# A change to a kernel

A Trainium2 kernel in raw Bass. Each change is traced through the code before it is run; then its result is given, and at the end why.

## The inputs

From the reference program:

~~~python
D_MODEL = 2048
BATCH = 1
SEQ = 256
DEPTH = 1
CTX_LEN = 256
GRID_W = 64
MIX_W = 2 * D_MODEL
SSD_W = MIX_W // 2
SSD_HEADS = 32
SSD_HEAD_DIM = SSD_W // SSD_HEADS
SSD_GROUPS = 8
SSD_STATE = 128
SSD_CHUNK = 128
CONV_W = 5
MLP_W = MIX_W - SSD_W
MLP_GROUPS = 16
MLP_GROUP_DIM = MLP_W // MLP_GROUPS
MLP_CHUNK = 128
GN = SSD_GROUPS * SSD_STATE
XBC_W = SSD_W + 2 * GN
DT_W = 2 * SSD_HEADS
IN_W = XBC_W + DT_W + SSD_W + 3 * MLP_W
EPS = 1e-6
DEPTH_2 = 2
N_EVEN = (DEPTH_2 + 1) // 2
N_ODD = DEPTH_2 // 2
A_HEAD_DIM = 64
A_HEADS = D_MODEL // 128
A_KV_HEADS = A_HEADS // 8
A_WIDTH = A_HEADS * A_HEAD_DIM
A_KV_WIDTH = A_KV_HEADS * A_HEAD_DIM
WINDOW = 128
A_BLOCK = 128
ROPE_THETA = 10000.0
B_HEAD_DIM = 128
B_HEADS = (D_MODEL // 2) // B_HEAD_DIM
B_WIDTH = B_HEADS * B_HEAD_DIM
B_CHUNK = 16
LB_FLOOR = 1e-30
C_HEAD_DIM = 128
C_HEADS = D_MODEL // C_HEAD_DIM
C_WIDTH = C_HEADS * C_HEAD_DIM
C_BLOCK = 128
EVEN_IN = sum(EVEN_SPLITS)
EVEN_MIX = A_WIDTH + B_WIDTH
def setup_inputs(seed=0):
    out = dict(first_inputs(seed))
    for name, value in second_inputs(seed + 1).items():
        if name != "x":
            out[name + "_2"] = value
    return out
def setup_inputs(seed=0):
    import zlib
    import numpy as np
    out = dict(_drawn_inputs(seed))
    spreads = {}
    factors = {'ctx': 4.622,
     'c_ctx': 4.426,
     'b_ada': 4.169,
     'g_post': 3.173,
     'conv_b': 8.0,
     'd_skip': 5.058,
     'g_ssd': 4.526,
     'g_v': 8.0,
     'b_s': 5.33,
     'g_mlp': 4.696,
     'ln_even_2': 4.652,
     'q_norm_a_2': 8.0,
     'k_norm_a_2': 8.0,
     'sinks_a_2': 7.825,
     'g_norm_b_2': 7.903,
     'ln_odd_2': 5.619}
    for name, (base, spread) in spreads.items():
        noise = np.random.default_rng([zlib.crc32(name.encode()), seed]).standard_normal(out[name].shape)
        drawn = base * np.exp(spread * noise) if base else spread * noise
        out[name] = __import__('jax').numpy.asarray(drawn.astype(out[name].dtype))
    for name, factor in factors.items():
        out[name] = (out[name] * factor).astype(out[name].dtype)
    return out
~~~

## The kernel

This version passes the check below. Parts that the changes do not touch are left out, as marked.

~~~python
import numpy as np
import concourse.bass as bass
from concourse import mybir
from contextlib import ExitStack
F32 = mybir.dt.float32
F32R = mybir.dt.float32r
ALU = mybir.AluOpType
ACT = mybir.ActivationFunctionType
AX = mybir.AxisListType
P = 128
D = 2048
KT = D // P
SEQ = 256
NT = SEQ // P
EPS = 1e-6
NCOL = 512
# ... lines 17 to 43 left out
VEC = {}
# ... lines 45 to 49 left out
CONST = [("ident", 128), ("le", 128), ("lt", 128), ("ge", 128), ("gt", 128), ("one", 128),
# ... lines 51 to 104 left out
GATE_BEAT = [-13, -11, -9, -7, -3] + [19 + (19 * n) // 13 for n in range(27)]
O1_ORDER = [(0, 1), (1, 1), (0, 0), (1, 0), (2, 1), (3, 1), (2, 0), (3, 0)]
O1_LAST = {r: n for n, (r, g) in enumerate(O1_ORDER) if not g}
GSUM_BEAT = [GATE_BEAT[8 * q + 7] for q in range(4)]
# ... lines 109 to 141 left out
def two_blocks_kernel(nc, ins, out):
    chunk0, c = {}, 0
    before, told = {}, {}
# ... lines 145 to 165 left out
    def at(name, kb, shape, dt=F32):
        t = nc.alloc_sbuf_tensor_at(name, shape, dt, offset=base + int(kb * 1024))
        return t
# ... lines 169 to 177 left out
    CON = at("con", kb, [P, NCONST]); kb += NCONST * 4 / 1024
    VT = at("vec_t", kb, [P, 4, P]); kb += 2
    BCS = at("bc_small", kb, [P, 160]); kb += 0.625
    kb += 0.5
    MOD = at("mod", kb, [P, 6, KT]); kb += 0.375
# ... lines 183 to 185 left out
    ACS = at("acs", kb, [P, 3, NT, 64]); kb += 1.5
# ... lines 187 to 189 left out
    con = lambda n, r=P: CON[0:r, CAT[n]:CAT[n] + dict(CONST)[n]]
    vec = lambda n, k, w=1: VT[:, VEC[n][0], VEC[n][1] + k:VEC[n][1] + k + w]
# ... lines 192 to 211 left out
    AW = at("dt_tmp", 120, [P, 4, 4, 64])
    A2 = at("dt_a", 126, [P, NT, 64])
    DTC = at("dt_cols", 124, [P, 2 * SEQ])
    V = at("v", 64, [P, NT, D])
    T = at("t", 96, [P, NT, D])
    WST = at("w_sT", 160, [P, MLP_G, P])
# ... lines 218 to 224 stand in the diff
    MM = at("m", 178.5, [P, 2, NT, SEQ])
    YT = at("y_tmp", 182.5, [P, NT, 256])
    SG = at("gate_tmp", 184.5, [P, NT, NCOL])
    GHI = at("g_hi", 112, [P, KT, SEQ], F32R)
    GLO = at("g_lo", 128, [P, KT, SEQ], F32R)
    X1 = at("x1", 144, [P, NT, D])
    O = at("o", 64, [P, NT, D])
    XR = at("x_again", 96, [P, NT, D])
    GG = at("gate_bc", 160, [P, D])
# ... lines 234 to 276 left out
    OC = at("oc", 96, [P, NT, D])
# ... lines 278 to 283 left out
    ACC = [nc.alloc_psum_tensor(f"acc{b}", [P, 512], F32) for b in range(4)]
    SB = [nc.alloc_psum_tensor(f"side{b}", [P, 512], F32) for b in range(4)]
    ctx = ExitStack()
    with ctx:
        def sem(name):
            return ctx.enter_context(nc.semaphore(name))
# ... lines 290 to 296 stand in the diff
        acc_done = [sem(f"acc_done{b}") for b in range(3)]
        acc_free = [sem(f"acc_free{b}") for b in range(4)]
        vec_ok, ada_done, ada_ok, mod_ok = sem("vec_ok"), sem("ada_done"), sem("ada_ok"), sem("mod_ok")
        pair_ok, zero_ok = sem("ident_pair_ok"), sem("zero_ok")
        h_ok = sem("h_ok")
        xt_in = gate_in + [x_in]
        act_seq, dve_seq = sem("act_seq"), sem("dve_seq")
        dtc_ok, dt_turned = sem("dtc_ok"), sem("dt_turned")
        z_ok, conv_ok, silu_ok, t_done, t_free = sem("z_ok"), sem("conv_ok"), sem("silu_ok"), sem("t_done"), sem("t_free")
        dtr_ok, dte_ok, dtl_ok, a_ok, cums_done, cums_ok = sem("dtr_ok"), sem("dte_ok"), sem("dtl_ok"), sem("a_ok"), sem("cums_done"), sem("cums_ok")
        xw_ok, st_done, st_free, bg_ok = sem("xw_ok"), sem("st_done"), sem("st_free"), sem("bg_ok")
        ws_in, gv_in = sem("ws_in"), sem("gv_in")
        v_ok, vstd_ok, vn_ok, sg_done, sg_ok = (sem(n) for n in ("v_ok", "vstd_ok", "vn_ok", "sg_done", "sg_ok"))
        gb_ok, yd_ok, cb_done, cbs_ok, yo_done, yo_used, masked, e_ok, m_ok, y_done, y_ok = (sem(n) for n in (
            "gb_ok", "yd_ok", "cb_done", "cbs_ok", "yo_done", "yo_used", "masked", "e_ok", "m_ok", "y_done", "y_ok"))
        t_ok, gate_ok, gate_free, tsq_ok, tstd_ok, tn_ok, h_turned, h_hi, h_lo = (sem(n) for n in (
            "t_ok", "gate_ok", "gate_free", "tsq_ok", "tstd_ok", "tn_ok", "h_turned", "h_hi", "h_lo"))
        yg_ok, ysq_ok, ystd_ok, yn_ok = (sem(n) for n in (
            "yg_ok", "ysq_ok", "ystd_ok", "yn_ok"))
        gg_done, gg_ok, osq_ok, o_ok, ostd_ok, x_ok = (sem(n) for n in (
            "gg_done", "gg_ok", "osq_ok", "o_ok", "ostd_ok", "x_ok"))
        nsq_ok, nrt_ok, rstd_ok = sem("norm_squares_ok"), sem("norm_root_ok"), sem("rstd_ok")
        rb_done, fs_ok = sem("rstd_rows_done"), sem("feat_scaled_ok")
        nb_in, hm_in, lb_sem, sig_ok, ki_ok, bq_ok = (sem(n) for n in (
            "nb_in", "hm_in", "lb_sem", "sig_ok", "ki_ok", "bq_ok"))
        wl_ok, at_done, at_ok, bi_ok = (sem(n) for n in (
            "wl_ok", "at_done", "at_ok", "bi_ok"))
        aq_ok, asq_ok, arms_ok, rope_ok, aq_turned, qt_ok = (sem(n) for n in (
            "aq_ok", "asq_ok", "arms_ok", "rope_ok", "aq_turned", "qt_ok"))
        sc_done, side_free, ms_ok, pe_ok, pt_done, pt_ok, pv_done, ya_ok = (sem(n) for n in (
            "sc_done", "side_free", "ms_ok", "p_exp_ok", "pt_done", "pt_ok", "pv_done", "ya_ok"))
        ob_done, obc_ok, obr_ok, y2_turned, y2_hi, yb_ok = (sem(n) for n in (
            "ob_done", "obc_ok", "obr_ok", "y2_turned", "y2_hi", "yb_ok"))
        y2_lo, aw_ok = sem("y2_lo"), sem("aw_ok")
        qk_ok, cv_ok, n3_ok, z_done, ab_ok, spm_ok, sum_done, w3_ok, oc_done, oc_ok = (sem(n) for n in (
            "qk_ok", "cv_ok", "n3_ok", "z_done", "ab_ok", "spm_ok", "sum_done", "w3_ok", "oc_done", "oc_ok"))
        zm_ok = sem("zm_ok")
        stored = sem("stored")
        rows_in = [sem(f"rows_in{x}") for x in range(2)]
# ... lines 336 to 356 left out
        dram = {n: ins[n] for n in ins}
        acs_dram = nc.dram_tensor("acs_scratch", (2, HEADS, SEQ), F32, kind="Internal").ap()
        w_of = {
            "w_in": dram["w_in"][0], "w_out": dram["w_out"][0], "w_in_even_2": dram["w_in_even_2"][0],
            "w_out_even_2": dram["w_out_even_2"][0], "w_in_odd_2": dram["w_in_odd_2"][0],
            "w_out_odd_2": dram["w_out_odd_2"][0],
        }
        w_of = {n: w.rearrange("(t p) n -> p t n", p=P) for n, w in w_of.items()}
        def split_steps(eng, one, ph, c, j, mid, evict, last=False, before_evict=3, start=3):
            n, nn = ncol_of[ph], next_ncol(ph, j)
            for u in range(3, UPC):
                if u >= start:
                    one(c, u, n)
                if u in mid:
                    mid[u]()
            for u in range(before_evict):
                if not last:
                    one(c + 1, u, nn)
                if UPC + u in mid:
                    mid[UPC + u]()
            evict()
        @block.sync
        def _(sp):
            sp.dma_start(CON[:, 0:P], dram["const_a"][:, 0:P]).then_inc(con_in, 16)
            for i in range(4):
                sp.dma_start(XT[:, i // 2, i % 2 * 8:i % 2 * 8 + 8, :].rearrange("p k t -> p (k t)"), dram["x_cols"][i]).then_inc(xt_in[i], 16)
            for kind, e, u in LOADS:
                if kind == "ada":
# ... lines 385 to 387 left out
                    sp.dma_start(ada_raw(n).rearrange("p j h n -> p (j h n)"), dram["ada_units"][n]).then_inc(ada_in[ada_slot(n)], 16)
                else:
# ... lines 390 to 392 left out
                    sp.dma_start(RAW[:, u % 4, :, 0:n], dram[name][u // 2]).then_inc(raw_in[u % 4], 16)
# ... lines 394 to 418 left out
            sp.dma_start(WST[:].rearrange("p g q -> p (g q)"), dram["w_s_cols"]).then_inc(ws_in, 16)
            sp.wait_ge(st_done, 8)
            sp.dma_start(GV[:], dram["g_v"][0].partition_broadcast(P)).then_inc(gv_in, 16)
# ... lines 422 to 425 left out
            def gate_load(b):
                for n in range(32):
                    if GATE_BEAT[n] == b:
                        if n == 0:
                            sp.wait_ge(y_ok, 8)
                        if n >= 3:
                            sp.wait_ge(gate_used, n - 2)
                        sp.dma_start(GS[:, n % 3].rearrange("p k n -> p (k n)"), dram["gate_units"][n]).then_inc(gate_in[n % 3], 16)
            for j in range(4):
                load("S", chunk0["S"] + j, 0, "w_in", off + j * NCOL, NCOL, side=lambda u: gate_load(8 * (j - 4) + u))
            cO = chunk0["O1"]
            for j, (r, g) in enumerate(O1_ORDER):
                if j == 4:
                    sp.wait_ge(h_turned, 8)
                    sp.dma_start(XR[:], dram["x"][0].rearrange("(t p) d -> p t d", p=P)).then_inc(x_in, 16)
                load("O1", cO + j, 0, "w_out", r * NCOL, NCOL, kt0=KT * g, side=lambda u: gate_load(8 * j + u))
            load("BF0", chunk0["BF0"], 0, "w_in_even_2", 3328, NCOL)
            for name, at_, n in (("q_norm_a_2", 0, 64), ("k_norm_a_2", 64, 64), ("sinks_a_2", 128, 16)):
                sp.dma_start(NB[:, at_:at_ + n], dram[name][0].partition_broadcast(P)).then_inc(nb_in, 16)
            sp.dma_start(GNC[:], dram["g_norm_b_2"].rearrange("o p -> p o")).then_inc(nb_in, 16)
            sp.wait_ge(x_ok, 8)
            sp.dma_start(HM[:], dram["const_b"].rearrange("p (l q) -> p l q", l=8)).then_inc(hm_in, 16)
# ... lines 448 to 471 left out
        def _(pe):
# ... lines 473 to 560 left out
            def ada(e, v):
                n = AW4 * e + v
                if v == 0 and e:
                    pe.wait_ge(mod_ok, e)
# ... lines 565 to 572 left out
                    o = nc.tensor.transpose(SB[3][:, k * P:(k + 1) * P], ADR[:, e % 2, k * P:(k + 1) * P], con("ident"))
# ... lines 574 to 586 left out
                    o = nc.tensor.matmul(ACC[1][:, x * P:(x + 1) * P], STAT[:, 12 + x:13 + x].to_broadcast([P, P]), con("ident"),
                                         start=True, stop=True)
# ... lines 589 to 612 left out
                    o = nc.tensor.transpose(SB[cb][:, t * P:(t + 1) * P], CV[:, cb, ZX + t * P:ZX + (t + 1) * P], con("ident"))
# ... lines 614 to 619 left out
                    o = nc.tensor.transpose(SB[cb][:, t * P:(t + 1) * P], v, con("ident"))
# ... lines 621 to 630 left out
            def cums():
# ... lines 632 to 644 left out
                for d, t, m0, m1 in ((0, 0, "le", None), (0, 1, "one", "le"), (1, 0, "ge", "one"), (1, 1, None, "ge")):
                    terms = [(m, s) for s, m in ((0, m0), (1, m1)) if m]
                    for x, (m, s) in enumerate(terms):
                        o = nc.tensor.matmul(SB[3][0:64, d * 256 + t * P:d * 256 + (t + 1) * P],
                                             A2[:, s], con(m),
                                             start=x == 0, stop=x == len(terms) - 1)
                o.then_inc(cums_done, 1)
            def turn_dt():
                pe.wait_ge(bc_in, 64)
                pe.wait_ge(dtc_ok, 1)
                pe.wait_ge(mod_ok, 8)
# ... lines 656 to 708 left out
            def ssd_y(g, r):
                pe.wait_ge(m_ok, g * 4 + r + 1)
                if g and r == 0:
                    pe.wait_ge(y_ok, g)
# ... lines 713 to 723 left out
            cV, cU, cM, cS, cO = (chunk0[n] for n in ("V", "U", "M", "S", "O1"))
# ... lines 725 to 729 left out
            chunk("U", cU + 1, 1, hooks={1: lambda: [mix(x) for x in range(4, 8)]})
            chunk("U", cU + 2, 2, hooks=ssd_hooks(0))
            chunk("U", cU + 3, 3, hooks=ssd_hooks(1))
            for i in range(2):
                chunk("M", i * 2 + cM, 0, i=i, hooks=ssd_hooks(i * 2 + 2))
# ... lines 735 to 754 stand in the diff
                if x >= 4:
                    pe.wait_ge(h_lo, 16 * k0 + 2 * (x - 3))
                else:
                    pe.wait_ge(prior[0], prior[1])
                for k in range(2):
                    for t in range(NT):
                        kt = 2 * x + k
                        o = nc.tensor.transpose(SB[b][:, k * SEQ + t * P:k * SEQ + (t + 1) * P], src[:, t, kt * P:(kt + 1) * P], con("ident"))
                o.then_inc(h_turned, 1)
            def gate_beats(j):
# ... lines 765 to 772 stand in the diff
            hk = {u: (lambda u=u: turn_half(T, tn_ok, 2, u + 1, 0, (y_ok, 8))) for u in range(7)}
            chunk("S", cS + 3, 3, hooks=hk)
            pe.wait_ge(h_lo, 16)
            for j, (r, g) in enumerate(O1_ORDER):
                hk = gate_beats(j)
                if j == 1:
# ... lines 779 to 781 left out
                chunk("O1", cO + j, j, kt0=KT * g, first=bool(g), last=not g, pair=r % 2, hooks=hk, split=j == 7)
            def turn_head(L, x):
                turn_half(X1, x_ok, 8 + 2 * (x // 2) + 2 if L else X1_DONE[x // 2], x, L + 2, ((gg_ok, 4), (y2_lo, 16))[L])
            def head_chunk(L, ph, c, turns):
                def ahead(u):
                    for x in turns.get(u, ()):
# ... lines 788 to 790 left out
            def rstd_rows(L):
                pe.wait_ge(rstd_ok, L + 1)
                pe.wait_ge(h_lo, 16 * (L + 3))
                for t in range(NT):
                    o = nc.tensor.matmul(SB[3][:, t * P:(t + 1) * P], ST3[:, 12 + t:13 + t].to_broadcast([P, P]), con("ident"),
                                         start=True, stop=True)
                o.then_inc(rb_done, 1)
            def att_level(hb, l):
# ... lines 799 to 808 left out
                for h in range(4):
                    if l == 8:
                        o = nc.tensor.matmul(SB[2 * (n % 2)][:, h * P:(h + 1) * P], KI[:, hb, h, 0:P],
                                             QD[:, hb, h, P:], start=True, stop=True)
                        continue
                    for k in range(NT):
                        sl = slice(k * P, (k + 1) * P)
# ... lines 816 to 827 left out
            def turn_q(n):
# ... lines 829 to 833 left out
                for y in range(2):
                    for t in range(NT):
                        pair = 2 * (n - (n > 2)) + y
                        src = KD[:, t, y].rearrange("p c e -> p (c e)") if n == 2 else AQ[:, t, pair * P:(pair + 1) * P]
                        o = nc.tensor.transpose(SB[n % 4][:, y * SEQ + t * P:y * SEQ + (t + 1) * P], src, con("ident"))
# ... lines 839 to 844 left out
            def scores(i):
                banks = [side_bank(SIDE_USER["scores", 2 * i + y]) for y in range(2)]
                for y in range(2):
                    r = slice(64 * y, 64 * y + 64)
                    nc.tensor.matmul(banks[y][:, 0:P], QT[r, i, 0:P], KTT[r, i // 4, P:], start=True, stop=True,
                                     tile_position=(64 * y, 0))
                for y in range(2):
                    r = slice(64 * y, 64 * y + 64)
                    nc.tensor.matmul(banks[y][:, P:384], QT[r, i, P:], KTT[r, i // 4, :], start=True, stop=True,
                                     tile_position=(64 * y, 0)).then_inc(sc_done, 1)
            def turn_p(h):
# ... lines 856 to 858 left out
                for k in range(3):
                    o = nc.tensor.transpose(SB[2 + h % 2][:, k * P:(k + 1) * P], PA[:, h % 4, k * P:(k + 1) * P], con("ident"))
# ... lines 861 to 995 left out
        def _(act):
            seq = Seq(act, act_seq)
            def hi(c, u, n):
# ... lines 999 to 1001 left out
                act.copy(WHI[:, u % 4, :, 0:n], RAW[:, u % 4, :, 0:n]).then_inc(hi_ready, 1)
            act.dma_start(VT[:, 0, 0:32], dram["vecs"][:, 0:32]).then_inc(con_in, 16)
# ... lines 1004 to 1006 left out
            act.copy(SC[:, :, 0:2], VT[:, 0, 0:32].rearrange("p (s k) -> p k s", s=2)).then_inc(sc_ok, 1)
# ... lines 1008 to 1015 left out
            def x_rows_out():
                act.wait_ge(xrow_done, 1)
                act.copy(RBX[:].rearrange("p a t -> p (a t)"), ACC[1][:]).then_inc(xrow_ok, 1)
            def modulate(kt):
                act.wait_ge(xr_ok, kt + 1)
                act.wait_ge(mod_ok, kt // 2 + 1)
                if kt >= 2:
                    act.wait_ge(h_ok, kt - 1)
                for dst in (HF[:, kt % 2, :].rearrange("p (a t) -> p a t", a=2), HHI[:, :, kt, :]):
                    for a in range(2):
                        o = act.activation(dst[:, a], XT[:, a, kt, :], ACT.Identity, scale=MOD[:, a, kt:kt + 1],
                                           bias=MOD[:, 2 + a, kt:kt + 1])
                o.then_inc(hh_ok, 1)
            def z_out(z, bank):
                act.copy(grid(z)[:, :, 2:2 + GRID_W], rows(bank))
                act.copy(z[:, ZX + 2:ZX + 2 + SEQ], bank[:, SEQ:]).then_inc(z_ok, 1)
            def evict_pair():
# ... lines 1033 to 1035 left out
                act.copy(DTC[:], SB[0][:]).then_inc(dtc_ok, 1)
# ... lines 1037 to 1046 left out
            def evict_feat(n, ph, j):
                for b4 in range(4):
# ... lines 1049 to 1053 left out
                    act.copy(grid(ZB[:, b4])[:, :, 2:2 + GRID_W], rows(ACC[b][:, (b4 % 2) * SEQ:(b4 % 2 + 1) * SEQ])).then_inc(z_ok, 1)
# ... lines 1055 to 1072 left out
            def dt_exp():
# ... lines 1074 to 1077 left out
                act.activation(AW[:, 1], AW[:, 1], ACT.Ln, bias=1.0).then_inc(dtl_ok, 1)
            def cum_out():
                act.wait_ge(cums_done, 1)
                s = SB[2][:, 0:128].rearrange("p (t h) -> p t h", t=NT)
                act.copy(ACS[:, 0], s).then_inc(cums_ok, 1)
# ... lines 1083 to 1090 left out
            def states_out(k):
                act.wait_ge(st_done, k * 2 + 1)
                for d in range(2):
                    act.wait_ge(st_done, k * 2 + d + 1)
                    act.copy(ST[:, d, bass.ds(k * 512, 512)], SB[d][:]).then_inc(st_free, 1)
            H = lambda f, *a: (lambda: f(*a))
            def first_hi(m):
# ... lines 1098 to 1101 left out
                act.copy(WHI[:, m % 4, :, 0:n], RAW[:, m % 4, :, 0:n]).then_inc(hi_ready, 1)
# ... lines 1103 to 1130 left out
            def x_last(cb):
# ... lines 1132 to 1134 left out
                act.copy(XC[:, :, cb * P:(cb + 1) * P], s[:, 2:4]).then_inc(t_free, 1)
# ... lines 1136 to 1143 left out
            def v_out(j):
                for t in range(NT):
                    b = 2 * (j % 2) + t
                    acc_wait("V", j, b)
                    act.copy(V[:, t, j * NCOL:(j + 1) * NCOL], ACC[b][:])
# ... lines 1149 to 1155 left out
            def mixed(x):
                act.wait_ge(sg_done, x + 1)
                for y in range(2):
                    g = 2 * x + y
                    o = act.activation(T[:, :, g * P:(g + 1) * P], SB[x % 4][:, y * 256:(y + 1) * 256].rearrange("p (t e) -> p t e", t=NT),
                                       ACT.Identity, bias=vec("b_s", g))
                o.then_inc(sg_ok, 1)
            def cb_out(g):
# ... lines 1164 to 1166 left out
                act.copy(CBS[:], SB[0][:].rearrange("p (k q) -> p k q", k=NT)).then_inc(cbs_ok, 1)
            def rows_load(g, x):
# ... lines 1169 to 1176 left out
                for r in range(2):
                    act.dma_start(EX[x][:, r].rearrange("p (d q) -> p d q", d=2)[:, :, 0:SEQ],
                                  acs_dram[:, bass.ds(h0 + r, 1), :].rearrange("d h q -> h d q")[0].partition_broadcast(P)
                                  ).then_inc(rows_in[x], 16)
            def exps(g, r):
# ... lines 1182 to 1184 left out
                for d, k, o0, n in ((0, 0, 0, 256), (0, 1, 256, P), (1, 0, 640, P), (1, 1, 384, 256)):
                    o = act.activation(e[:, o0:o0 + n], e[:, o0:o0 + n], ACT.Exp,
                                       bias=ACS[:, 1, k, bass.ds(g * 4 + (32 * d + r), 1)])
# ... lines 1188 to 1202 left out
            cV, cU, cM, cS, cO = (chunk0[n] for n in ("V", "U", "M", "S", "O1"))
# ... lines 1204 to 1223 left out
                        if n_prev + 4 * t + q:
                            act.wait_ge(done_, n_prev + 4 * t + q)
                        act.activation(DUMP[:], src[:, t, q * NCOL:(q + 1) * NCOL], ACT.Square,
                                       accum_out=STAT[:, col + 4 * t + q:col + 4 * t + q + 1]).then_inc(done_, 1)
            def root(s, c):
                act.wait_ge(s, 1)
# ... lines 1230 to 1238 stand in the diff
                    kt = 2 * x + k
                    act.activation(dst[:, kt, :], SB[x % 4][:, k * SEQ:(k + 1) * SEQ], ACT.Copy,
                                   scale=vec(gname, kt)).then_inc(h_hi, 1)
            def y_squares(j):
                act.wait_ge(yg_ok, 2 * j + 2)
                for t in range(NT):
# ... lines 1245 to 1256 left out
            sqrt_table()
            hi(cO, 3, NCOL)
            y_squares(3)
            hi(cO, 4, NCOL)
            root(ystd_ok, 52)
            for u in range(5, 8):
                hi(cO, u, NCOL)
            for u in range(3):
                hi(cO + 1, u, NCOL)
            def lower_bound_exp():
                act.wait_ge(lb_sem, 1)
                act.activation(LBC[:, 5], LBC[:, 5], ACT.Exp).then_inc(lb_sem, 1)
            def o_out(r, ts=range(NT)):
                for t in ts:
                    b = 2 * (r % 2) + t
                    acc_wait("O1", O1_LAST[r], b)
                    if r or t:
# ... lines 1274 to 1292 stand in the diff
                act.activation(STAT[:, 58 + t:59 + t], STAT[:, 56 + t:57 + t], ACT.Sqrt).then_inc(ostd_ok, 1)
            C2 = chunk0["BF0"]
            hi(C2, 0, NCOL)
            o_root(0)
            hi(C2, 1, NCOL)
            hi(C2, 2, NCOL)
            o_out(3, (1,))
# ... lines 1300 to 1346 left out
            def att_wide(hb):
                n = hb * 9 + 8
                act.wait_ge(at_done, n + 1)
                act.copy(AT8[:, hb], SB[2 * (n % 2)][:].rearrange("p (h q) -> p h q", h=4)).then_inc(aw_ok, 1)
# ... lines 1351 to 1388 left out
            def softmax(h):
# ... lines 1390 to 1393 left out
                act.activation(m[:, 3, :], m[:, 1, :], ACT.Exp, bias=NB[:, 128 + h:129 + h]).then_inc(pe_ok, 1)
            def pt_out(h):
# ... lines 1396 to 1398 left out
                act.copy(PT[:, h % 2], SB[2 + h % 2][:, 0:384].rearrange("p (k q) -> p k q", k=3)).then_inc(pt_ok, 1)
# ... lines 1400 to 1500 left out
            def soft_abs(h):
# ... lines 1502 to 1507 left out
                act.activation(t, t, ACT.Ln, bias=1.0).then_inc(ab_ok, 1)
# ... lines 1509 to 1522 left out
            def y3_high(x):
                act.wait_ge(y2_turned, 8 + x + 1)
                act.copy(GHI[:, 2 * x:2 * x + 2, :].rearrange("p k t -> p (k t)"),
# ... lines 1526 to 1548 left out
        def _(dve):
# ... lines 1550 to 1558 left out
            dve.tensor_tensor(IDD[:], con("ident")[:, 0:64], con("ident")[:, 64:128], ALU.add).then_inc(pair_ok, 1)
# ... lines 1560 to 1564 left out
            def mod(e):
# ... lines 1566 to 1569 left out
                seq(dve.tensor_reduce(ADP[:], strips, AX.X, ALU.add))
                for h, b in ((0, 2 * e), (2, 16 + 2 * e)):
                    o = dve.tensor_tensor(ADAV[:, b:b + 2], ADP[:, h:h + 2],
                                          VT[:, 1, b:b + 2].unsqueeze(2).to_broadcast([P, 2, 2]), ALU.add)
                seq(o)
                k = slice(2 * e, 2 * e + 2)
                for s in range(2):
                    dve.tensor_copy(MOD[:, 2 + s, k], ADAV[:, k, s])
                    o = dve.scalar_tensor_tensor(MOD[:, s, k], ADAV[:, 16 + 2 * e:18 + 2 * e, s], 1.0,
                                                 vec("g_pre", 2 * e, 2), ALU.add, ALU.mult)
                o.then_inc(mod_ok, 1)
            def x_reduce(i):
                dve.wait_ge(nsq_ok, i + 1)
                dve.tensor_reduce(SSX[:, i, :], SQX[i % 2][:].rearrange("p k t -> p t k"), AX.X, ALU.add).then_inc(xss_ok, 1)
            def x_mean():
                dve.wait_ge(xsum_done, 1)
                dve.tensor_scalar(STAT[:, 4:8], ACC[0][:, 0:4], 1.0 / D, EPS, ALU.mult, ALU.add).then_inc(nrt_ok, 1)
                dve.wait_ge(nrt_ok, 2)
                dve.reciprocal(STAT[:, 12:16], STAT[:, 8:12]).then_inc(nrt_ok, 1)
            def x_scale(kt):
                if kt == 0:
                    dve.wait_ge(xrow_ok, 1)
# ... lines 1592 to 1616 stand in the diff
                for t in range(NT):
                    seq(dve.tensor_tensor(O[:, t, s_], O[:, t, s_], GG[:, s_], ALU.mult))
            def gate_beats(j, more={}):
                def beat(s):
                    if s in more:
                        more[s]()
                    for n in range(32):
                        if GATE_BEAT[n] == 8 * j + s:
# ... lines 1625 to 1631 stand in the diff
            def halve(kt):
                dve.wait_ge(hh_ok, kt + 1)
                f = HF[:, kt % 2, :].rearrange("p (a t) -> p a t", a=2)
                dve.tensor_tensor(HLO[:, :, kt, :], f, HHI[:, :, kt, :].bitcast(F32), ALU.subtract).then_inc(h_ok, 1)
            for i in range(4):
                x_reduce(i)
# ... lines 1638 to 1642 left out
            def first_lo(m):
# ... lines 1644 to 1648 left out
                sub(WLO[:, m % 4, :, 0:256], slice(0, 256))
                sub(WHI[:, m % 4, :, 320:384], slice(256, 320)).then_inc(lo_ready, 1)
# ... lines 1651 to 1683 left out
            def conv(n, blk, cb, ctx=True):
# ... lines 1685 to 1692 left out
                seq(dve.tensor_scalar(v[:, 0:end], z[:, 2:2 + end], w(2), VT[:, 1, bass.ds(blk + 48, 1)], ALU.mult, ALU.add))
                for k in (0, 1, 3):
                    seq(dve.scalar_tensor_tensor(v[:, 0:end], z[:, k:k + end], w(k), v[:, 0:end], ALU.mult, ALU.add))
                dve.scalar_tensor_tensor(v[:, 0:end], z[:, 4:4 + end], w(4), v[:, 0:end], ALU.mult, ALU.add).then_inc(conv_ok, 1)
# ... lines 1697 to 1705 left out
            def weigh(k, first=False):
# ... lines 1707 to 1709 left out
                for d in range(2):
                    for t in range(NT):
                        o = dve.tensor_tensor(XW[:, d, t, :].rearrange("p (h e) -> p h e", e=HD),
                                              XC[:, t, :].rearrange("p (h e) -> p h e", e=HD),
                                              WCX[:, t, bass.ds(k * 8 + d * 32, 8)].unsqueeze(2).to_broadcast([P, 8, HD]),
                                              ALU.mult)
                    o.then_inc(xw_ok, 1)
            def dt_bias():
                dve.wait_ge(dt_turned, 1)
                dve.wait_ge(bc_in, 64)
                dve.tensor_tensor(AW[:, 0], SB[3][:, 0:256].rearrange("p (t h) -> p t h", t=4),
                                  BCS[:, 0:64].unsqueeze(1).to_broadcast([P, 4, 64]), ALU.add).then_inc(dtr_ok, 1)
                dve.wait_ge(dtr_ok, 1)
                dve.scalar_tensor_tensor(AW[:, 1], AW[:, 0], -1.0, AW[:, 0], ALU.mult, ALU.max).then_inc(dtr_ok, 1)
            def dt_soft():
# ... lines 1725 to 1728 left out
                dve.tensor_tensor(AW[:, 3], DTV[:], AW[:, 2, 0].unsqueeze(1).to_broadcast([P, 4, 64]), ALU.mult).then_inc(a_ok, 1)
# ... lines 1730 to 1766 left out
            def mean_root(ready, n, col, c, s):
                dve.wait_ge(ready, n)
                seq(dve.tensor_reduce(STAT[:, c:c + 2], STAT[:, col:col + 8].rearrange("p (t q) -> p t q", t=NT), AX.X, ALU.add))
                dve.tensor_scalar(STAT[:, c:c + 2], STAT[:, c:c + 2], 1.0 / D, EPS, ALU.mult, ALU.add).then_inc(s, 1)
# ... lines 1771 to 1812 left out
            def y_sum(g):
                dve.wait_ge(y_done, g * 4 + 4)
                y = Y[:, :, bass.ds(g * 256, 256)]
                dve.tensor_tensor(y, SB[2][:].rearrange("p (t e) -> p t e", t=NT), y, ALU.add).then_inc(y_ok, 1)
# ... lines 1817 to 1819 left out
            def gated(dst, ph, j, n, s):
                if ph == "S":
                    dve.wait_ge(y_ok, min(8, 2 * j + 2))
# ... lines 1823 to 1829 left out
            cV, cU, cM, cS, cO = (chunk0[n] for n in ("V", "U", "M", "S", "O1"))
# ... lines 1831 to 1884 left out
            def o_part(r, ts=range(NT)):
                for t in ts:
# ... lines 1887 to 1892 left out
                    else:
                        dve.wait_ge(gg_ok, r + 1)
                        dve.tensor_tensor(O[:, t, s], ACC[b][:], GG[:, s], ALU.mult).then_inc(o_ok, 1)
                    dve.wait_ge(o_ok, 2 * r + t + 1)
                    dve.sem_inc(acc_free[b], 1)
            split_steps(dve, lo, "O1", cO + 1, 1, {u: H(half_lo, HLO[:, 0], HHI[:, 0], "g_ssd", u - 3, 1) for u in range(3, 11)},
                        nothing)
# ... lines 1900 to 1903 left out
                split_steps(dve, lo, "O1", cO + j, j, gate_beats(j, more), evict, before_evict=3 if j < 7 else 0)
            def o_mean(t):
                dve.wait_ge(osq_ok, 7 + t)
                seq(dve.tensor_reduce(STAT[:, 56 + t:57 + t], STAT[:, 16 + 4 * t:20 + 4 * t], AX.X, ALU.add))
                dve.tensor_scalar(STAT[:, 56 + t:57 + t], STAT[:, 56 + t:57 + t], 1.0 / D, EPS, ALU.mult,
                                  ALU.add).then_inc(ostd_ok, 1)
# ... lines 1910 to 1912 left out
            def x_part(n):
                t, q = X1_ORDER[n]
                s_ = slice(q * NCOL, (q + 1) * NCOL)
                dve.scalar_tensor_tensor(X1[:, t, s_], O[:, t, s_], STAT[:, 58 + t:59 + t], XR[:, t, s_],
                                         ALU.mult, ALU.add).then_inc(x_ok, 1)
            def rstd(L):
                dve.wait_ge(nsq_ok, 8 * L + 12)
                seq(dve.tensor_reduce(ST3[:, 14:16], ST3[:, 0:8].rearrange("p (t q) -> p t q", t=NT), AX.X, ALU.add))
                dve.tensor_scalar(ST3[:, 8:10], ST3[:, 14:16], 1.0 / D, EPS, ALU.mult, ALU.add).then_inc(nrt_ok, 1)
# ... lines 1922 to 1987 left out
            def level_up(hb, l):
# ... lines 1989 to 1996 left out
                dve.tensor_tensor(k[:, :, 0:s], k[:, :, 0:s], f[:, :, 1:2].to_broadcast([P, n, s]), ALU.mult).then_inc(wl_ok, 1)
# ... lines 1998 to 2041 left out
            def mean_of(dst, src, squared):
# ... lines 2043 to 2046 left out
                dve.tensor_scalar(ST2[:, 0, :, dst], ST2[:, 1, :, dst], 1.0 / A_D, EPS, ALU.mult, ALU.add).then_inc(arms_ok, 1)
# ... lines 2048 to 2077 left out
            def weigh_out(h):
                dve.wait_ge(pv_done, h + 1)
                dve.tensor_tensor(YA[:, :, h * A_D:(h + 1) * A_D], SB[2 + h % 2][:, 384:512].rearrange("p (t e) -> p t e", t=NT),
                                  SMX[:, h % 4, 5].unsqueeze(2).to_broadcast([P, NT, A_D]), ALU.mult).then_inc(ya_ok, 1)
# ... lines 2082 to 2087 left out
            def hgrn_mean():
                dve.tensor_scalar(STB[:, 0], STB[:, 1], 1.0 / B_D, EPS, ALU.mult, ALU.add).then_inc(obr_ok, 1)
# ... lines 2090 to 2162 left out
            def residual(j):
                for t in range(NT):
# ... lines 2165 to 2167 left out
                    dve.tensor_tensor(X1[:, t, s], ACC[b][:], X1[:, t, s], ALU.add).then_inc(x_ok, 1)
# ... lines 2169 to 2214 left out
            def mask_scores(h):
# ... lines 2216 to 2219 left out
                dve.tensor_tensor(z, z, NM3[:].unsqueeze(1).to_broadcast([P, 2, P]), ALU.add).then_inc(zm_ok, 1)
# ... lines 2221 to 2257 left out
            def result(j):
                for t in range(NT):
                    b = 2 * pair_of("O3", j) + t
                    full(dve, "O3", j, b)
                    s = slice(j * NCOL, (j + 1) * NCOL)
                    dve.tensor_tensor(X1[:, t, s], ACC[b][:], X1[:, t, s], ALU.add).then_inc(x_ok, 1)
# ... lines 2264 to 2280 left out
        def _(pool):
            pool.dma_start(VT[:, 0, 32:], dram["vecs"][:, 32:P]).then_inc(vec_in, 16)
            pool.dma_start(VT[:, 1:].rearrange("p t r -> p (t r)"), dram["vecs"][:, P:]).then_inc(vec_in, 16)
            pool.wait_ge(ada_used, 28)
            pool.dma_start(CON[:, P:], dram["const_a"][:, P:]).then_inc(bc_in, 16)
            pool.dma_start(BCS[:, 0:64], dram["dt_bias"].rearrange("o d h -> (o d h)").partition_broadcast(P)).then_inc(bc_in, 16)
            pool.dma_start(BCS[:, 64:128], dram["a_log"].rearrange("o d h -> (o d h)").partition_broadcast(P)).then_inc(bc_in, 16)
            pool.dma_start(BCS[:, 128:160], dram["d_skip"][0].partition_broadcast(P)).then_inc(bc_in, 16)
# ... lines 2289 to 2297 left out
            def group(g, first=False):
# ... lines 2299 to 2302 left out
                pool.tensor_tensor(Y[:, :, bass.ds(g * 256, 256)].rearrange("p t (r e) -> p t r e", r=RH),
                                   XH[:, :, bass.ds(g * 256, 256)].rearrange("p t (r e) -> p t r e", r=RH),
                                   BCS[:, bass.ds(g * 4 + 128, 4)].unsqueeze(1).unsqueeze(3).to_broadcast([P, NT, RH, HD]),
                                   ALU.mult).then_inc(yd_ok, 1)
            pool.wait_ge(silu_ok, 32)
            def mask(g, x):
# ... lines 2309 to 2311 left out
                for r in range(2):
                    pool.tensor_tensor(e[:, r].rearrange("p (d q) -> p d q", d=2)[:, :, 256:],
                                       e[:, r, P:P + 512].rearrange("p (d q) -> p d q", d=2)[:, :, 0:P], neg, ALU.add)
                for d, o0 in ((0, 0), (1, 512)):
                    o = pool.tensor_tensor(e[:, :, o0:o0 + P], e[:, :, o0:o0 + P],
                                           neg[:, d].unsqueeze(1).to_broadcast([P, 2, P]), ALU.add)
                o.then_inc(masked, 1)
            pool.wait_ge(bc_in, 64)
            group(0, True)
            mask(0, 0)
            mask(0, 1)
            with pool.Fori(1, GROUPS) as g:
# ... lines 2324 to 2334 stand in the diff
    get = lambda n: np.asarray(inputs[n])
    cols = lambda a: a.reshape(-1, P).T
    conv = get("conv_w")[0].reshape(-1, P)
    of = {n: get(n) for _t in VEC_TILES for n, _ in _t if not n.startswith("conv_w")}
    of["conv_w0"], of["conv_w1"] = conv[0:128], conv[128:160]
# ... lines 2340 to 2347 stand in the diff
    ada = w_ada[:, :2 * D].reshape(AW4, 4, P, 2, UPC, 256).transpose(4, 0, 2, 1, 3, 5)
    gate = w_ada[:, 2 * D:].reshape(UPC, 2, P, 4, NCOL).transpose(3, 0, 2, 1, 4)
    first = w_in.reshape(UPC, 2, P, IN_W).transpose(0, 2, 1, 3)
    odd = np.concatenate([first[..., SSD_W + NCOL:SSD_W + NCOL + 256], first[..., XBC_W:XBC_W + DT_W]], -1)
    return {"ada_units": lay(ada).reshape(UPC * AW4, P, 2048), "gate_units": lay(gate).reshape(32, P, 2 * NCOL),
            "w_even": lay(first[..., SSD_W:SSD_W + NCOL]), "w_odd": lay(odd)}
def kernel(**inputs):
# ... lines 2355 to 2358 left out
    arrays = {name: np.ascontiguousarray(inputs[name]) for name in _INS}
    arrays["const_a"], arrays["const_b"] = const_a, const_b
    arrays |= column_layouts(inputs)
    arrays |= unit_layouts(np.asarray(inputs["w_ada"])[0], np.asarray(inputs["w_in"])[0])
    ins = {name: nc.dram_tensor(f"in_{name}", a.shape, mybir.dt.from_np(a.dtype), kind="ExternalInput").ap()
           for name, a in arrays.items()}
    out = nc.dram_tensor("out_x", (1, SEQ, D), F32, kind="ExternalOutput").ap()
# ... lines 2366 to 2368 left out
~~~

## The check

Each version is built for the chip and then run in the instruction-level simulator with its race detector on. The run must end, and the outputs must be finite and agree with the reference within bounds. A version can fail by a data race, a semaphore race, a deadlock, NaN or inf, wrong values, a read of memory that it has not written, or a refusal by the build. The simulator fills memory that was never written with NaN and refuses most reads of bytes that still belong to an earlier tile.

## Change 1, to the kernel above

~~~diff
--- before.py
+++ after.py
@@ -218,7 +218,7 @@
     GV = at("g_v_bc", 184, [P, D])
     Y = at("y", 64, [P, NT, D])
     GS = at("gate_w", 168, [P, 3, 2, NCOL])
-    GAC = at("gate_sum", 180, [P, NCOL])
+    GAC = at("gate_sum", 180, [P, 2, NCOL])
     GB = at("grp_bc", 168, [P, 2, SEQ])
     CBS = at("cb", 170, [P, NT, SEQ])
     EX = [at("ex_a", 160, [P, 2, 768]), at("ex_b", 172.5, [P, 2, 768])]
@@ -290,7 +290,7 @@
         con_in, vec_in, x_in, bc_in = sem("con_in"), sem("vec_in"), sem("x_in"), sem("bc_in")
         sc_ok, xss_ok, xsum_done = sem("sc_ok"), sem("xss_ok"), sem("xsum_done")
         xrow_done, xrow_ok, xr_ok = sem("xrow_done"), sem("xrow_ok"), sem("xr_ok")
-        gate_in, gate_used, gsum_done = [sem(f"gate_in{x}") for x in range(3)], sem("gate_used"), sem("gsum_done")
+        gate_in, gate_used, gac_in = [sem(f"gate_in{x}") for x in range(3)], sem("gate_used"), sem("gac_in")
         raw_in = [sem(f"raw_in{s}") for s in range(4)]
         ada_in, ada_used, hh_ok = [sem(f"ada_in{s}") for s in range(EARLY + RING)], sem("ada_used"), sem("hh_ok")
         hi_ready, lo_ready, unit_used = sem("hi_ready"), sem("lo_ready"), sem("unit_used")
@@ -735,20 +735,11 @@
                 chunk("M", i * 2 + (cM + 1), 1, i=i, hooks=ssd_hooks(i * 2 + 3))
             chunk("S", cS, 0, hooks=ssd_hooks(6))
             chunk("S", cS + 1, 1, hooks=ssd_hooks(7))
-            def gate_sum(q):
+            def gate_rows(q):
                 pe.wait_ge(gate_used, q * 8 + 8)
                 if q == 0:
                     pe.wait_ge(h_lo, 32)
-                for k in range(4):
-                    o = nc.tensor.matmul(SB[q][:, k:k + 1], GAC[:, k * P:(k + 1) * P], con("one")[:, 0:1],
-                                         start=True, stop=True)
-                o.then_inc(gsum_done, 1)
-            def gate_rows(b):
-                pe.wait_ge(mod_ok, 9 + b)
-                for k in range(4):
-                    o = nc.tensor.matmul(SB[b][:, k * P:(k + 1) * P], MOD[:, 4, 4 * b + k:4 * b + k + 1].to_broadcast([P, P]),
-                                         con("ident"), start=True, stop=True)
-                o.then_inc(gg_done, 1)
+                nc.tensor.matmul(SB[q][:], con("one"), GAC[:, q % 2, :], start=True, stop=True).then_inc(gg_done, 1)
             def turn_half(src, ok, n_ok, x, k0, prior):
                 b = x % 4
                 pe.wait_ge(ok, n_ok)
@@ -765,8 +756,6 @@
                 def beat(b):
                     for q in range(4):
                         if b == GSUM_BEAT[q]:
-                            gate_sum(q)
-                        if b == GSUM_BEAT[q] + 3:
                             gate_rows(q)
                 return {u: (lambda u=u: beat(8 * j + u)) for u in range(UPC)}
             chunk("S", cS + 2, 2, hooks={7: lambda: turn_half(T, tn_ok, 2, 0, 0, (y_ok, 8))})
@@ -1230,9 +1219,6 @@
                 act.activation(STAT[:, c + 2:c + 4], STAT[:, c:c + 2], ACT.Sqrt).then_inc(s, 1)
             def sqrt_table():
                 act.activation(STAT[:, 62:63], STAT[:, 42:43], ACT.Sqrt)
-            def gate_row_out(b):
-                act.wait_ge(gg_done, b + 1)
-                act.copy(GG[:, b * NCOL:(b + 1) * NCOL], SB[b][:]).then_inc(gg_ok, 1)
             def half_hi(dst, gname, x, k0):
                 act.wait_ge(h_turned, 8 * k0 + x + 1)
                 for k in range(2):
@@ -1274,19 +1260,14 @@
                         act.wait_ge(osq_ok, 2 * r + t)
                     act.activation(DUMP[:], ACC[b][:], ACT.Square,
                                    accum_out=STAT[:, 16 + 4 * t + r:17 + 4 * t + r]).then_inc(osq_ok, 1)
-            def gate_beats(j):
-                return {s: H(gate_row_out, q) for q in range(4)
-                        for s in range(3, 11) if 8 * j + s == GSUM_BEAT[q] + 8}
             split_steps(act, hi, "O1", cO + 1, 1, {u: H(half_hi, HHI[:, 0], "g_ssd", u - 3, 1) for u in range(3, 11)}, nothing)
             for j in range(2, 8):
                 r, g = O1_ORDER[j]
-                mid = gate_beats(j)
-                if j == 2:
-                    mid[4] = lower_bound_exp
+                mid = {4: lower_bound_exp} if j == 2 else {}
                 if j < 7:
                     split_steps(act, hi, "O1", cO + j, j, mid, nothing if g else H(o_out, r))
                 else:
-                    split_steps(act, hi, "O1", cO + j, j, mid, lambda: (gate_row_out(3), sqrt_table(), o_out(3, (0,))),
+                    split_steps(act, hi, "O1", cO + j, j, mid, lambda: (sqrt_table(), o_out(3, (0,))),
                                 before_evict=0)
             def o_root(t):
                 act.wait_ge(ostd_ok, 2 * t + 1)
@@ -1592,25 +1573,22 @@
                 dve.tensor_tensor(XT[:, :, kt, :], XT[:, :, kt, :], RBX[:], ALU.mult).then_inc(xr_ok, 1)
             def gate_mac(n):
                 dve.wait_ge(gate_in[n % 3], (n // 3 + 2) * 16)
+                q = n // 8
                 if n % 8 == 0:
-                    if n:
-                        dve.wait_ge(gsum_done, n // 8)
+                    dve.wait_ge(gac_in, 16 * q + 16)
                 else:
                     dve.wait_ge(gate_used, n)
                 for kk in range(2):
-                    w, c_ = GS[:, n % 3, kk, :], vec("c", 2 * (n % 8) + kk)
-                    if n % 8 == 0 and kk == 0:
-                        seq(dve.tensor_scalar(GAC[:], w, c_, None, ALU.mult))
-                        continue
-                    o = dve.scalar_tensor_tensor(GAC[:], w, c_, GAC[:], ALU.mult, ALU.add)
+                    o = dve.scalar_tensor_tensor(GAC[:, q % 2], GS[:, n % 3, kk, :], vec("c", 2 * (n % 8) + kk), GAC[:, q % 2],
+                                                 ALU.mult, ALU.add)
                     if kk == 0:
                         seq(o)
                 o.then_inc(gate_used, 1)
-            def gate_col_out(q):
-                dve.wait_ge(gsum_done, q + 1)
-                s_ = slice(4 * q, 4 * q + 4)
-                seq(dve.tensor_tensor(MOD[:, 5, s_], SB[q][:, 0:4], vec("b_ada", 32 + 4 * q, 4), ALU.add))
-                dve.tensor_tensor(MOD[:, 4, s_], MOD[:, 5, s_], vec("g_post", 4 * q, 4), ALU.mult).then_inc(mod_ok, 1)
+            def gate_row_out(q):
+                s_ = slice(q * NCOL, (q + 1) * NCOL)
+                dve.wait_ge(bc_in, 80)
+                dve.wait_ge(gg_done, q + 1)
+                dve.tensor_tensor(GG[:, s_], SB[q][:], GG[:, s_], ALU.mult).then_inc(gg_ok, 1)
             def gate_mult(q):
                 dve.wait_ge(gg_ok, q + 1)
                 s_ = slice(q * NCOL, (q + 1) * NCOL)
@@ -1625,7 +1603,7 @@
                             gate_mac(n)
                     for q in range(4):
                         if GSUM_BEAT[q] + 4 == 8 * j + s:
-                            gate_col_out(q)
+                            gate_row_out(q)
                         if q < 2 and GSUM_BEAT[q] + 9 == 8 * j + s:
                             gate_mult(q)
                 return {s: (lambda s=s: beat(s)) for s in range(3, 11)}
@@ -2324,11 +2302,18 @@
                 group(g)
                 mask(g, 0)
                 mask(g, 1)
+            pool.wait_ge(y_ok, 8)
+            for q in range(4):
+                if q >= 2:
+                    pool.wait_ge(gg_done, q - 1)
+                pool.dma_start(GAC[:, q % 2], dram["gate_bias"][q]).then_inc(gac_in, 16)
+                if q == 0:
+                    pool.dma_start(GG[:], dram["g_post"][0].partition_broadcast(P)).then_inc(bc_in, 16)
             pool.wait_ge(h_turned, 32)
             pool.tensor_scalar(NEG3[:, 0], con("ge"), -1.0, None, ALU.mult)
             pool.tensor_scalar(NEG3[:, 1], con("one"), -1.0, None, ALU.mult)
             pool.tensor_scalar(NM3[:], con("ge"), -1e30, None, ALU.mult).then_inc(n3_ok, 1)
-_INS = ("x", "w_in", "dt_bias", "a_log", "d_skip", "g_v", "w_out", "w_in_even_2",
+_INS = ("x", "g_post", "w_in", "dt_bias", "a_log", "d_skip", "g_v", "w_out", "w_in_even_2",
         "q_norm_a_2", "k_norm_a_2", "sinks_a_2", "g_norm_b_2", "w_out_even_2", "w_in_odd_2", "w_out_odd_2")
 def column_layouts(inputs):
     lay = np.ascontiguousarray
@@ -2340,8 +2325,10 @@
     vecs = np.zeros((P, 4, P), np.float32)
     for n, (t, r, k) in VEC.items():
         vecs[:, t, r:r + k] = cols(of[n])
+    bias = np.zeros((4, P, NCOL), np.float32)
+    bias[:, 0] = get("b_ada").reshape(-1)[2 * D:].reshape(4, NCOL)
     x = np.stack([get("x")[0], get("ctx")[0]]).transpose(0, 2, 1).reshape(2, 2, 8, P, SEQ).transpose(0, 1, 3, 2, 4)
-    return {"vecs": vecs.reshape(P, 4 * P), "x_cols": lay(x).reshape(4, P, 8 * SEQ),
+    return {"vecs": vecs.reshape(P, 4 * P), "gate_bias": bias, "x_cols": lay(x).reshape(4, P, 8 * SEQ),
             "w_s_cols": lay(get("w_s")[0].transpose(2, 0, 1)).reshape(P, MLP_G * P)}
 def unit_layouts(w_ada, w_in):
     lay = np.ascontiguousarray
~~~

### Trace

1. The hunks in order.
- `GAC` grows from `[P, NCOL]` to `[P, 2, NCOL]` at 180 KiB.
- `gsum_done` is replaced by `gac_in`.
- PE: `gate_sum` and the old `gate_rows` become one matmul per q into `SB[q]`, incrementing `gg_done`. The beat at GSUM+3 goes.
- ACT: `gate_row_out` and `gate_beats` go, as does the call before the last `o_out`.
- DVE: `gate_mac` always accumulates into `GAC[:, q % 2]` and waits `gac_in` at n % 8 == 0. `gate_col_out` becomes `gate_row_out`, writing `GG`.
- Pool: four `gate_bias` DMAs on `gac_in` and one `g_post` DMA into `GG` on `bc_in`.
- Host: `g_post` joins `_INS`, and `gate_bias` is `[4, P, 512]`.

2. Space of `GAC`. 2*512*4 = 4096 B, so it covers 180 to 184 KiB. `GS` is 168 to 180, `GV` starts at 184 and `SG` at 184.5. The new upper half overlaps `MM` (178.5 to 182.5) and `YT` (182.5 to 184.5).
Can the DMA land while these are live? Pool first does `pool.wait_ge(y_ok, 8)`. `y_sum(7)` gives the eighth increment after `dve.wait_ge(y_done, g * 4 + 4)`, that is 32, so the PE reads of `MM` are over. The uses of `YT` are in lines left out; its shape is one group of 256 columns, which fits work before `y_sum`. No printed line uses either later.

3. `GG` is at 160 to 168 KiB and is now written soon after `y_ok` 8, earlier than the ACT copies were. It overlaps `WST` and `ex_a` (160 to 166). `WST` is read by the mixes, hooked in the U chunks, and `ex_a` feeds the group work that ends in `y_done`. Both precede `y_ok` 8 as printed. No other printed buffer lies there.

4. Values. DMA q places 512 bias values in partition 0 and zeros in the others of `GAC[:, q % 2]`. Eight units of two `scalar_tensor_tensor` add `w * c`. The matmul with `con("one")` as 128x128 stationary sums over partitions: out[m, n] is the sum over k of GAC[k, n], the same on every m. The bias counts once. `get("b_ada").reshape(-1)[2 * D:]` starts at 4096, which equals the old column 32 of 128. `GG` then becomes that row times `g_post`, the old product in row form. A 512-column fp32 output is one 2 KiB bank. The DVE multiply has one PSUM input and one SBUF input, and all operands start at partition 0. Values and operands hold.

5. Beats. `GATE_BEAT[7]` = 19 + 38//13 = 21; indices 15, 23 and 31 give 33, 45 and 57. `gate_row_out` falls at 25, 37, 49 and 61, which are (j=2, s=9), (4, 5), (5, 9) and (7, 5); each is reachable, since j=7 with `before_evict=0` still runs s = 3 to 7. `gate_mult` is at 30 and 42, after rows 0 and 1. `o_part(2)` at the end of j=6 needs `gg_ok` 3 (beat 49), and `o_part(3)` needs `gg_ok` 4 (beat 61). All are earlier on DVE.

6. Is there a cycle of waits? DVE n=0 waits `gac_in` 16; Pool issues that after `y_ok` 8, which comes from DVE itself before these beats, and the SP load also waits for it. n=16 at beat 19 + 209//13 = 35 waits `gac_in` 48, whose DMA needs `gg_done` 1 from PE beat 21. n=24 at beat 19 + 361//13 = 46 needs `gg_done` 2 from PE beat 33. No cycle. Pool's later `h_turned` 32 comes after the second `gg_done`.

7. Bank reuse and removed waits. `gate_rows(0)` keeps `h_lo` 32, so the earlier contents of `SB` have been used. `turn_head` with L=0 waits `(gg_ok, 4)`, now raised by the DVE instruction that reads `SB[q]`, so the bank is released by its real reader. `mod_ok` now stops at 8; the printed waits above 8 were in the removed `gate_rows`. Waits in left-out lines cannot be checked.

8. Reuse of `GAC`. The q=2 DMA overwrites slot 0 after `pool.wait_ge(gg_done, 1)`: the matmul that read it has completed, and that matmul waited for `gate_used` 8. q=3 likewise waits for 2. Between n=7 and n=8 DVE drops the `gate_used` wait, but n=8 writes the other slot. Ordered.

9. `bc_in`. Four earlier DMAs bring it to 64, and Pool itself waits 64 before `group(0, True)`. The fifth, `GG`, brings 80, and `dve.wait_ge(bc_in, 80)` asks for the full sum. No partial count can satisfy it.

10. `gac_in`. Pool's trips are:
- q=0: DMA into `GAC[:, 0]`, +16; then the `GG` DMA on `bc_in`.
- q=1: no wait, because `if q >= 2` is false; DMA into `GAC[:, 1]`, +16 on the same `gac_in`.
- q=2: wait `gg_done` 1, then DMA, +16.

DVE at n=0 waits `gac_in` 16 * 0 + 16 = 16 and then reads and writes `GAC[:, 0]`. Can that 16 come from a mixture? Both DMAs are in flight, and nothing orders q=1's issue after q=0's completion. The Trainium skill, DMA: Bandwidth & Descriptors, says that the 16 of a DMA issued from Pool consists of one increment from each of 16 engines that finish independently, and that two DMAs in flight on one semaphore can meet the lower wait before the first has landed. For example, 12 from q=0 and 4 from q=1 make 16 while four engines' partitions of slot 0 are missing.
Does a common Pool queue close it? The same page says completion order does not follow from a shared queue, and nothing orders DMAs across engines. Within one engine a strongly ordered increment follows earlier writes, but a fast engine may post both its increments before a slow one posts its first.

11. Does any other wait separate them? The `GG` DMA between them has no wait. DVE's `gate_in[0]` concerns the loads into `XT` and `GS`, not `GAC`. The wait for 16 thus stands alone before the first `GAC[:, 0]` access.
At q=2 the same recurs: `gg_done` 1 shows that the q=0 group was consumed but nothing about q=1's DMA, so q=1 and q=2 may both feed the wait for 32. q=3 is better placed: `gg_done` 2 implies that DVE passed 32, though q=2 may still be in flight.

12. The neighbouring code shows the contrast. `gate_in[n % 3]`, `raw_in[u % 4]` and `xt_in[i]` each give an in-flight slot its own semaphore, and `bc_in` waits for the sum of what is outstanding. `gac_in` is one semaphore for two slots, with a partial wait.

13. Weighing. Placement, values, beats, banks and slot reuse close on printed lines. The fault is `dve.wait_ge(gac_in, 16 * q + 16)`, met at n=0, where the increments of the q=0 and q=1 DMAs can both satisfy 16. The lack of order holds on every schedule, and the race detector can see it without bad values. The resulting unordered access to `GAC[:, 0]` is the same fault named as a data race, but the wait is met first. The forecast is a semaphore race on `gac_in`; the remaining doubt is whether the detector takes two DMAs from the Pool queue as ordered.

Verdict before the run: it fails with a semaphore race (chance of passing: 20 in 100).

### Result

The version failed with a semaphore race.

~~~text
SemaphoreRace: DVE (I-18080) waits for semaphore $114 gac_in >= 16, which can be met by Pool (I-20324) (incremented it to 16) and also by Pool (I-20326) (incremented it to 32): on hardware the wait may pass after either.
~~~

## Trying a fix

Step 10 found it: DVE's `gac_in >= 16` is open to Pool's q=0 (I-20324) and q=1 (I-20326) DMAs; step 11 extends it to q=2. Each later increment must follow the counted ones. Waiting on Pool before each issue supplies that without another semaphore.

~~~diff
--- before.py
+++ after.py
@@ -2305,4 +2305,6 @@
             pool.wait_ge(y_ok, 8)
             for q in range(4):
+                if q:
+                    pool.wait_ge(gac_in, 16 * q)
                 if q >= 2:
                     pool.wait_ge(gg_done, q - 1)
~~~

Pool now issues DMA q only after `gac_in` reached 16 * q, so its increment follows those counted by every earlier DVE wait. The `GG` DMA still leaves before the first new wait, and no new cycle arises because these waits depend only on DMAs already issued. The remaining risk is a second fault hidden behind the first, such as a left-out user of `YT` or of the bytes under `GG`. Chance of passing: 84 in 100.

The patched version passed the check.

The run confirms that the added wait clears the reported race and that no second fault shows; the patched version was not run on a chip. It cures the fault, with more order than needed: DMAs q=0 and q=1 no longer overlap. "Each later increment must follow the counted ones" is too strong, because an increment ordered after the DVE wait is safe too. No other `gac_in` wait needs mending.

## Why change 1 failed

The Trainium skill's DMA page decides it: engines finish independently, and two DMAs in flight on one semaphore can together meet the lower wait. Before the change no DMA wrote `GAC`: DVE began each group with `dve.tensor_scalar(GAC[:], w, c_, None, ALU.mult)`, after `gsum_done` from the second group on.

Results on a chip could be wrong: stale partitions could be accumulated, and late bytes of the bias DMA could overwrite sums.

The trace in hindsight. Step 10 decided it. Step 11 found the same exposure at the wait for 32, which the message does not name. One remark in step 11 is wrong: q=3 is not better placed. It is issued after `gg_done` 2 while q=2 may still be in flight, so both may feed the wait for 48. The added Pool waits remove both exposures too.

Steps 2, 3 and 7 leaned on left-out lines, for the uses of `YT`, for other buffers under `GG` and for other waits. The doubt in step 13 is settled: the checker does not take the `gac_in` increments of these two DMAs from Pool's queue as ordered. The patched version passes, which supports the closures on placement, banks and values in the simulator.

To carry over. When several DMAs increment one semaphore, list which of them can be in flight together; a wait below their sum does not identify the earlier one, even when both come from one queue.
